# A change to a kernel

A Trainium2 kernel in raw Bass. Each change is traced through the code before it is run; then its result is given, and at the end why.

## The inputs

From the reference program:

~~~python
D_MODEL = 2048
BATCH = 1
SEQ = 256
DEPTH = 2
N_A_LAYERS = DEPTH // 2
N_B_LAYERS = DEPTH - N_A_LAYERS
GLA_HEADS = 4
GLA_QK_DIM = D_MODEL // 2
GLA_V_DIM = D_MODEL
GLA_DK = GLA_QK_DIM // GLA_HEADS
GLA_DV = GLA_V_DIM // GLA_HEADS
GLA_GATE_RANK = 16
GLA_GATE_TAU = 16.0
GLA_CHUNK = 64
GLA_IN_DIM = 2 * GLA_QK_DIM + 2 * GLA_V_DIM + GLA_GATE_RANK
SB_HEADS = 16
SB_HEAD_DIM = D_MODEL // SB_HEADS
SB_DIM = SB_HEADS * SB_HEAD_DIM
SB_Q_BLOCK = 128
D_FF = 4 * D_MODEL
N_MOD = 6
DEEPNORM_ALPHA = (2.0 * DEPTH) ** 0.25
DEEPNORM_BETA = (8.0 * DEPTH) ** -0.25
LN_EPS = 1e-5
RMS_EPS = 1e-5
kernel_name = "yoco_gla_stickbreaking_deepnorm_adaln"
_drawn_inputs = setup_inputs
def setup_inputs(seed: int = 0) -> dict:
    key = jax.random.key(seed)
    ks = jax.random.split(key, 24)
    def nrm(k, shape, std):
        return jax.random.normal(k, shape, jnp.float32) * std
    d = D_MODEL
    gla_col_scale = jnp.concatenate([
        jnp.ones((2 * GLA_QK_DIM,), jnp.float32),
        jnp.full((GLA_V_DIM,), DEEPNORM_BETA, jnp.float32),
        jnp.ones((GLA_V_DIM + GLA_GATE_RANK,), jnp.float32)])
    kv_col_scale = jnp.concatenate([
        jnp.ones((SB_DIM,), jnp.float32), jnp.full((SB_DIM,), DEEPNORM_BETA, jnp.float32)])
    return {
        "x": nrm(ks[0], (BATCH, SEQ, d), 1.0),
        "c": nrm(ks[1], (BATCH, d), 1.0),
        "ada_w": nrm(ks[2], (DEPTH, d, N_MOD * d), 0.1 * d ** -0.5),
        "ada_b": nrm(ks[3], (DEPTH, N_MOD * d), 0.01),
        "ln_g": 1.0 + nrm(ks[4], (DEPTH, 2, d), 0.02),
        "ln_b": nrm(ks[5], (DEPTH, 2, d), 0.02),
        "gla_w_in": nrm(ks[6], (N_A_LAYERS, d, GLA_IN_DIM), d ** -0.5) * gla_col_scale,
        "gla_w_gate_up": nrm(ks[7], (N_A_LAYERS, GLA_GATE_RANK, GLA_QK_DIM), GLA_GATE_RANK ** -0.5),
        "gla_b_gate": nrm(ks[8], (N_A_LAYERS, GLA_QK_DIM), 0.5),
        "gla_norm_g": 1.0 + nrm(ks[9], (N_A_LAYERS, GLA_DV), 0.02),
        "gla_w_out": nrm(ks[10], (N_A_LAYERS, GLA_V_DIM, d), DEEPNORM_BETA * GLA_V_DIM ** -0.5),
        "kv_ada_w": nrm(ks[11], (d, 2 * d), 0.1 * d ** -0.5),
        "kv_ada_b": nrm(ks[12], (2 * d,), 0.01),
        "w_kv": nrm(ks[13], (d, 2 * SB_DIM), d ** -0.5) * kv_col_scale,
        "sb_w_q": nrm(ks[14], (N_B_LAYERS, d, SB_DIM), d ** -0.5),
        "sb_w_out": nrm(ks[15], (N_B_LAYERS, SB_DIM, d), DEEPNORM_BETA * SB_DIM ** -0.5),
        "mlp_w1": nrm(ks[16], (DEPTH, d, D_FF), d ** -0.5),
        "mlp_b1": nrm(ks[17], (DEPTH, D_FF), 0.02),
        "mlp_w2": nrm(ks[18], (DEPTH, D_FF, d), DEEPNORM_BETA * D_FF ** -0.5),
        "mlp_b2": nrm(ks[19], (DEPTH, d), 0.02),
    }
def setup_inputs(seed=0):
    import zlib
    import numpy as np
    out = dict(_drawn_inputs(seed))
    spreads = {}
    factors = {'ada_b': 4.379,
     'gla_norm_g': 25.36,
     'kv_ada_w': 4.094,
     'kv_ada_b': 25.624,
     'mlp_b1': 4.353,
     'mlp_b2': 2.965}
    for name, (base, spread) in spreads.items():
        noise = np.random.default_rng([zlib.crc32(name.encode()), seed]).standard_normal(out[name].shape)
        drawn = base * np.exp(spread * noise) if base else spread * noise
        out[name] = __import__('jax').numpy.asarray(drawn.astype(out[name].dtype))
    for name, factor in factors.items():
        out[name] = (out[name] * factor).astype(out[name].dtype)
    return out
~~~

## The kernel

This version passes the check below. Parts that the changes do not touch are left out, as marked.

~~~python
import concourse.bass as bass
import numpy as np
from concourse import mybir
from collections import defaultdict
from contextlib import ExitStack
P = 128
D = 2048
SEQ = 256
TOK = SEQ // P
KT = D // P
FF = 4 * D
RANK = 16
TAU = 16.0
CHUNK = 64
# ... lines 15 to 19 left out
SB_H = 16
DH = D // SB_H
ALPHA = 4.0 ** 0.25
EPS = 1e-5
TW = 1024
SW = 512
# ... lines 26 to 60 left out
Z_AT = [T0["ak"] + 15 + 6 * p for p in range(SB_H // 2)]
HEAD_AT = [T0["av"] + 8 * (p // 2) + 12 + p % 2 for p in range(SB_H // 2)]
# ... lines 63 to 67 left out
def build_kernel(nc, tiles, mods, c_t, x_rows, mod_b, ln_t, b1_t, bg_t, w_gl, wgu, normg_t, ln_rows, b2_rows, out):
# ... lines 69 to 71 left out
    with ctx:
        def sb(name, shape, dt=F32):
            return ctx.enter_context(nc.sbuf_tensor(name, shape, dt))
        def sem(name):
            return ctx.enter_context(nc.semaphore(name))
        raw = sb("raw", [P, RING, TW])
        w_hi = sb("w_hi", [P, RING, TW], F32R)
        w_lo = sb("w_lo", [P, RING, TW], F32R)
        mod_w = sb("mod_w", [P, 2, D])
        cs = sb("cs", [P, D])
        X = sb("X", [P, TOK, D])
        h_hi = sb("h_hi", [P, KT, SEQ], F32R)
        h_lo = sb("h_lo", [P, KT, SEQ], F32R)
        R = sb("R", [P, 8 * D])
        G = sb("G", [P, D])
# ... lines 87 to 94 stand in the diff
        mod_t = sb("mod_t", [P, N_MODT])
        mod_bt = sb("mod_bt", [P, N_MODT])
        lnt = sb("lnt", [P, 4 * 2 * KT])
        b1t = sb("b1t", [P, 2 * FF // P])
        bgt = sb("bgt", [P, GJ])
        normg = sb("normg", [P, GLA_DV // P])
        coef = sb("coef", [P, 4, KT])
        coef2 = sb("coef2", [P, 4, KT])
        c_col = sb("c_col", [P, 2, KT])
        g_col = sb("g_col", [P, KT])
        stats = sb("stats", [P, TOK, 4, 6])
        mv = sb("mv", [P, TOK, 2])
        rstd = sb("rstd", [P, 8])
        ssq = sb("ssq", [P, 8])
        eps = sb("eps", [P, 1])
        ps = ctx.enter_context(nc.psum_tensor("ps", [P, 8, 512], F32))
# ... lines 111 to 116 left out
        SC = R[:, kk_at[NCH]:kk_at[NCH] + D].rearrange("p (h s t) -> p h s t", h=GLA_H, s=TOK)
# ... lines 118 to 120 left out
        glT = S[0:RANK, TW:TW + SEQ]
# ... lines 122 to 124 left out
        decay = sb("decay", [P, GJ, NCH])
        kT = R[:, 0:2 * D].rearrange("p (h t) -> p h t", h=SB_H)
        aV = R[:, 2 * D:4 * D].rearrange("p (a d) -> p a d", a=TOK)
        qT = R[:, 4 * D:6 * D].rearrange("p (h t) -> p h t", h=SB_H)
        ZW = SEQ + P
        wk = [[R[:, 6 * D + (2 * a + b) * 2 * ZW:6 * D + (2 * a + b + 1) * 2 * ZW].rearrange("p (h c) -> p h c", h=2)
# ... lines 131 to 135 left out
        raw_loaded = [sem(f"raw_loaded{i}") for i in range(RING)]
        mod_loaded = [sem(f"mod_loaded{i}") for i in range(2)]
        c_loaded, x_loaded, setup_loaded = sem("c_loaded"), sem("x_loaded"), sem("setup_loaded")
        ln_loaded, b2_loaded, out_stored = sem("ln_loaded"), sem("b2_loaded"), sem("out_stored")
        lead_loaded = [sem(f"lead_loaded{i}") for i in range(LEAD_BUFS)]
        consts_made, sc_cleared = sem("consts_made"), sem("sc_cleared")
        c_diag, c_spread, diag_made = sem("c_diag"), sem("c_spread"), sem("diag_made")
        mod_b_loaded, gl_loaded = sem("mod_b_loaded"), sem("gl_loaded")
        xt_copied, lead_coef, gl_done = sem("xt_copied"), sem("lead_coef"), sem("gl_done")
        hi_ready, lo_ready, tile_used, mod_done = sem("hi_ready"), sem("lo_ready"), sem("tile_used"), sem("mod_done")
        c_ln, c_log, c_sig, cs_ready = sem("c_ln"), sem("c_log"), sem("c_sig"), sem("cs_ready")
        coef_ready, xn_ready, x_updated = sem("coef_ready"), sem("xn_ready"), sem("x_updated")
        h_turned, h_full, h_hi_ready, h_lo_ready = (sem(n) for n in ("h_turned", "h_full", "h_hi_ready", "h_lo_ready"))
        rows_copied, blocks_turned = sem("rows_copied"), sem("blocks_turned")
        turned_act, turned_dve, squared = sem("turned_act"), sem("turned_dve"), sem("squared")
        src_hi, src_lo = sem("src_hi"), sem("src_lo")
        g_made, g_spread, g_copied = sem("g_made"), sem("g_spread"), sem("g_copied")
        var_ready, rstd_ready = sem("var_ready"), sem("rstd_ready")
        act_step, dve_step = sem("act_step"), sem("dve_step")
        gl_copied, gate_done, gate_sum = sem("gl_copied"), sem("gate_done"), sem("gate_sum")
        gate_ln, bc_ready, decay_ready = sem("gate_ln"), sem("bc_ready"), sem("decay_ready")
# ... lines 157 to 164 stand in the diff
            return {H_GLAO: 6 + pr % 2, H_KV: 4 + pr % 2}.get(occ, 4 + pr % 4)
        HALF_AT = {2 * i: i for i in range(HALF_BODY_MODS)}
        def mod_positions(per_body):
            return {j: i for i, j in enumerate(MOD_AT[per_body])}
        CONSTS, SETUP = 11, 80
        GATE_BANK = [4, 2, 4, 2]
        HALF_END = [[T0[n] + k * (h + 1) for h in range(2)] for n, k in (("go", 16), ("d0", 64), ("ao", 16), ("d1", 64))]
        LN_LOADS = [32, 64, 96, 128]
        @block.sync
        def _(sp):
# ... lines 175 to 213 left out
            for half in range(2):
                for tok in range(TOK):
                    cols = slice(half * TW, (half + 1) * TW)
                    sp.wait_ge(x_updated, 3 + TOK * half + tok + 1)
                    sp.dma_start(out[tok * P:(tok + 1) * P, cols], X[:, tok, cols]).then_inc(out_stored, 16)
            sp.wait_ge(out_stored, 16 * 2 * TOK)
        @block.gpsimd
        def _(pool):
            nc.gpsimd.memset(ident[:], 0.0).then_inc(diag_made, 1)
            nc.gpsimd.memset(ones[:], 1.0).then_inc(diag_made, 1)
            pool.wait_ge(diag_made, 2)
            nc.gpsimd.affine_select(out=ident[:], in_=ident[:], compare_op=ALU.not_equal, fill=1.0, base=0,
                                    pattern=[[-1, P]], channel_multiplier=1).then_inc(diag_made, 1)
# ... lines 227 to 246 stand in the diff
            nc.gpsimd.memset(SC, 0.0).then_inc(sc_cleared, 1)
            def load_rows(l):
                pool.dma_start(Bg[l], ln_rows[l, 0, :, :]).then_inc(ln_loaded, 16)
                pool.dma_start(Bb[l], ln_rows[l, 1, :, :]).then_inc(ln_loaded, 16)
            def load_b2(layer):
                pool.wait_ge(squared, 16 * (layer + 1))
                pool.dma_start(S[:], b2_rows[layer, :, :]).then_inc(b2_loaded, 16)
# ... lines 254 to 258 left out
            pool.wait_ge(a_exp, SB_H // 2)
# ... lines 260 to 264 left out
        def _(act):
            steps = [0]
            def link(ins):
                steps[0] += 1
                ins.then_inc(act_step, 1)
                act.wait_ge(act_step, steps[0])
# ... lines 271 to 288 left out
                def f():
                    act.wait_ge(tile_used, done)
                    if s is not None:
                        act.wait_ge(blocks_turned, s)
                    nc.scalar.activation(dst, ps[:, 2 * par:2 * par + 2, :], ACT.Copy).then_inc(rows_copied, 1)
# ... lines 294 to 296 left out
            def relu(s, i, layer, first=False):
                def f():
                    act.wait_ge(blocks_turned, s + 1)
                    if not (first and layer == 0):
                        act.wait_ge(squared, 16 * layer + i)
                    for blk in range(4):
                        col = 64 * layer + 4 * i + blk
                        ins = nc.scalar.activation(turned_buf[:, blk * SEQ:(blk + 1) * SEQ], ps[:, 6 + blk // 2, (blk % 2) * SEQ:(blk % 2 + 1) * SEQ],
                                                   ACT.Relu, bias=b1t[:, bass.ds(col, 1)])
                    ins.then_inc(turned_act, 1)
                return f
            def keep_turned(s, dst, scale=1.0):
                def f():
                    act.wait_ge(blocks_turned, s + 1)
                    nc.scalar.activation(dst, ps[:, 6:8, :].rearrange("p a n -> p (a n)"), ACT.Copy, scale=scale)\
                      .then_inc(turned_act, 1)
# ... lines 313 to 335 left out
                def f():
                    h_full_pair(occ, pr, co)
                    h_split_pair(occ, pr, used)
# ... lines 339 to 346 left out
            def gate_rows(occ, r):
                def f():
                    bank = GATE_BANK[occ]
                    if occ == 0:
                        act.wait_ge(blocks_turned, N_GLA_TURNED)
                    act.wait_ge(g_spread, 2 * occ + r + 1)
                    nc.scalar.activation(G[:, r * TW:(r + 1) * TW], ps[:, bank:bank + 2, :].rearrange("p a n -> p (a n)"), ACT.Copy)\
                      .then_inc(g_copied, 1)
                return f
            def norm_scale(occ, t=None):
                for tok in range(TOK):
# ... lines 358 to 361 left out
                    nc.scalar.activation(rstd[:, tok:tok + 1], rstd[:, tok:tok + 1], ACT.Exp, scale=-0.5).then_inc(rstd_ready, 1)
# ... lines 363 to 370 left out
            nc.scalar.activation(c_col[:, 1, :], c_col[:, 1, :], ACT.Exp).then_inc(c_sig, 1)
            act.wait_ge(c_spread, 1)
            nc.scalar.activation(cs[:], ps[:, 0:4, :].rearrange("p a n -> p (a n)"), ACT.Copy).then_inc(cs_ready, 1)
            act.wait_ge(consts_made, CONSTS)
# ... lines 375 to 389 left out
            def gl_out():
                act.wait_ge(gl_done, 1)
                nc.scalar.activation(glT, ps[0:RANK, 6, 0:SEQ], ACT.Copy).then_inc(gl_copied, 1)
# ... lines 393 to 402 left out
            def decays1():
                act.wait_ge(bc_ready, 1)
                nc.scalar.activation(flat(gEq), bc_f, ACT.Exp, scale=1.0 / TAU).then_inc(decay_ready, 1)
                nc.scalar.activation(decay[:], bc_f.rearrange("p (j n t) -> p j n t", j=GJ, t=CHUNK)[:, :, :, CHUNK - 1],
                                     ACT.Exp, scale=1.0 / TAU).then_inc(decay_ready, 1)
            def decays2():
                nc.scalar.activation(flat(gEki), bc_f, ACT.Exp, scale=-1.0 / TAU).then_inc(decay_ready, 1)
            def decays3():
                act.wait_ge(bc_ready, 2)
                nc.scalar.activation(flat(gEks), tmp_f, ACT.Exp, scale=1.0 / TAU).then_inc(decay_ready, 1)
            def v_out(i, dst, t):
                return rows_out(t + ST * (i + 1), i % 2, dst[:, :, i * SW:(i + 1) * SW])
            def scores_out():
                act.wait_ge(scores_done, 1)
                act.wait_ge(sc_cleared, 1)
                nc.scalar.activation(SC[:, :, 0, P:SEQ], ps[:, 4:8, P:SEQ], ACT.Copy).then_inc(scores_copied, 1)
            K, V, RR, O = T0["gq1"], T0["gv"], T0["gr"], T0["go"]
            rows3 = lambda v: v.rearrange("p (a n) -> p a n", a=TOK)
            for j, (bank, dst) in enumerate(((2, gla_rows[1]), (0, gla_rows[0]), (4, gla_rows[2]))):
                def f(j=j, bank=bank, dst=dst):
                    act.wait_ge(tile_used, K - LEAD_TILES + j + 1)
                    nc.scalar.activation(rows3(dst), ps[:, bank:bank + 2, :], ACT.Copy).then_inc(rows_copied, 1)
# ... lines 425 to 436 left out
                def f():
                    act.wait_ge(o_done, h + 1)
                    for tok in range(TOK):
                        link(nc.scalar.activation(o_junk, ps[:, 4 + tok, :], ACT.Square, accum_out=ssq[:, 2 * h + tok:2 * h + tok + 1]))
                return f
            def o_out(h):
                def f():
                    two = slice(2 * h, 2 * h + 2)
                    link(nc.scalar.activation(rstd[:, two], ssq[:, two], ACT.Ln, scale=1.0 / GLA_DV, bias=eps[:]))
                    link(nc.scalar.activation(rstd[:, two], rstd[:, two], ACT.Exp, scale=-0.5))
                    for tok in range(TOK):
                        ins = nc.scalar.activation(gO[:, tok, h * GLA_DV:(h + 1) * GLA_DV], ps[:, 4 + tok, :], ACT.Identity,
                                                   scale=rstd[:, 2 * h + tok:2 * h + tok + 1])
                    ins.then_inc(o_copied, 1)
                return f
            def r_abs(i):
                def f():
                    act.wait_ge(tile_used, RR + ST * (i + 1))
                    if i:
                        act.wait_ge(o_ready, i)
                    else:
                        act.wait_ge(blocks_turned, N_GLA_TURNED)
                    link(nc.scalar.activation(staged(), ps[:, 2 * (i % 2):2 * (i % 2) + 2, :], ACT.Abs))
                return f
            def r_exp(i):
                return lambda: link(nc.scalar.activation(rows_buf, rows_buf, ACT.Exp, scale=-1.0))
            def r_log1p(i):
                return lambda: nc.scalar.activation(rows_buf, rows_buf, ACT.Ln, bias=1.0).then_inc(r_ln, 1)
            def r_gate(i):
                def f():
                    act.wait_ge(r_log, i + 1)
                    nc.scalar.activation(rows_buf, rows_buf, ACT.Exp).then_inc(r_sig, 1)
# ... lines 469 to 481 left out
            def mlp(layer):
# ... lines 483 to 493 left out
                def split_src(kt, slot, m, made):
                    def f():
                        act.wait_ge(tile_used, m)
                        act.wait_ge(squared, 16 * layer + made)
                        nc.scalar.activation(h_hi[:, slot:slot + 2, :], R[:, bass.ds(kt * SEQ, 2 * SEQ)].rearrange("p (a t) -> p a t", a=2),
                                             ACT.Copy).then_inc(src_hi, 1)
# ... lines 500 to 515 left out
            for i in range(8):
                t = Q + 8 * i
                dst, scale = (qT, DH ** -0.5) if i < 4 else (kT, 1.0)
# ... lines 519 to 522 left out
            for pr in range(PAIRS):
                H[Q + 27 + pr].append(h_pair(H_KV, pr, co=coef, used=Q + 24 + pr + 1))
            for i in range(4):
                H[V + 8 * i + 10].append(v_out(i, aV, V))
            def z_part(p):
                def f():
                    if p < 2:
# ... lines 530 to 544 stand in the diff
                    act.wait_ge(head_done, p + 1)
                    nc.scalar.activation(qT[:, 2 * p:2 * p + 2, :], ps[:, 6 + p % 2, :].rearrange("p (a t) -> p a t", a=2), ACT.Copy)\
                      .then_inc(head_kept, 1)
                return f
            def o_split(p):
                def f():
                    act.wait_ge(head_kept, p + 1)
                    act.wait_ge(tile_used, V + 24 + p + 1)
                    nc.scalar.activation(h_hi[:, 2 * p:2 * p + 2, :], qT[:, 2 * p:2 * p + 2, :], ACT.Copy).then_inc(head_hi, 1)
# ... lines 554 to 560 stand in the diff
            for i in range(1, 8):
                body(Q + BODY * i)
            norm_scale(2, T0["u1"])
            mlp(1)
        @block.vector
        def _(dve):
            steps = [0]
            def link(ins):
                steps[0] += 1
                ins.then_inc(dve_step, 1)
                dve.wait_ge(dve_step, steps[0])
            def split_tile(t, slot, first=False):
# ... lines 573 to 575 left out
                nc.vector.tensor_tensor(w_lo[:, slot, :], raw[:, slot, :], w_hi[:, slot, :].bitcast(F32), ALU.subtract)\
                  .then_inc(lo_ready, 1)
            def mod_tile(a, buf, loaded, lap):
                dve.wait_ge(loaded, 16 * lap)
                nc.vector.scalar_tensor_tensor(buf, buf, 1.0, cs[:], ALU.mult, ALU.mult,
# ... lines 581 to 598 left out
            def make_coef(co, scale, shift, ln):
                sc, sh = MOD[scale], MOD[shift]
                dve.wait_ge(mod_done, max(sc, sh) + KT)
                link(nc.vector.tensor_tensor(co[:, 2, :], mod_t[:, sc:sc + KT], mod_bt[:, sc:sc + KT], ALU.add))
                link(nc.vector.tensor_tensor(co[:, 1, :], mod_t[:, sh:sh + KT], mod_bt[:, sh:sh + KT], ALU.add))
                g, b = lnt[:, 2 * ln * KT:(2 * ln + 1) * KT], lnt[:, (2 * ln + 1) * KT:(2 * ln + 2) * KT]
                link(nc.vector.scalar_tensor_tensor(co[:, 3, :], co[:, 2, :], 1.0, b, ALU.add, ALU.mult))
                link(nc.vector.tensor_tensor(co[:, 1, :], co[:, 1, :], co[:, 3, :], ALU.add))
                nc.vector.scalar_tensor_tensor(co[:, 0, :], co[:, 2, :], 1.0, g, ALU.add, ALU.mult).then_inc(coef_ready, 1)
            def h_pair(occ, pr):
                dve.wait_ge(h_hi_ready, PAIRS * occ + pr + 1)
                full = turned_buf[:, (pr % 2) * 512:(pr % 2 + 1) * 512]
                nc.vector.tensor_tensor(h_lo[:, 2 * pr:2 * pr + 2, :], full.rearrange("p (a t) -> p a t", a=2),
                                        h_hi[:, 2 * pr:2 * pr + 2, :].bitcast(F32), ALU.subtract).then_inc(h_lo_ready, 1)
# ... lines 613 to 615 left out
            def gate_column(occ, name):
                g = MOD[name]
                dve.wait_ge(mod_done, g + KT)
                nc.vector.scalar_tensor_tensor(g_col[:], mod_t[:, g:g + KT], 1.0, mod_bt[:, g:g + KT], ALU.add, ALU.add).then_inc(g_made, 1)
            def residual(occ, half, tok, alpha, ns=(0, 1)):
                bank = {(0, 0): 0, (0, 1): 4, (1, 0): 2, (1, 1): 6}[half, tok] + ns[0]
                at, width = half * TW + ns[0] * SW, len(ns) * SW
                cols = slice(at, at + width)
# ... lines 624 to 660 left out
            def update_piece(l, q, mult):
                tok, cols = q // 2, slice((q % 2) * TW, (q % 2 + 1) * TW)
                def f():
                    if q == 0 and mult:
                        dve.wait_ge(ln_loaded, LN_LOADS[l])
                        dve.wait_ge(h_turned, PAIRS * {0: H_M0, 1: H_KV, 2: H_M1}[l] + PAIRS)
                        dve.wait_ge(xn_ready, 4 * (l + 1))
                    row = (Bg if mult else Bb)[l][:, cols]
                    ins = nc.vector.tensor_tensor(X[:, tok, cols], X[:, tok, cols], row, ALU.mult if mult else ALU.add)
                    if q == 3 and not mult:
                        ins.then_inc(x_updated, 1)
                    else:
                        link(ins)
# ... lines 674 to 681 left out
            nc.vector.scalar_tensor_tensor(c_col[:, 1, :], c_col[:, 0, :], 0.0, c_col[:, 1, :], ALU.min, ALU.subtract).then_inc(c_log, 1)
# ... lines 683 to 685 left out
            nc.vector.tensor_tensor(S[:].rearrange("p (j n) -> p j n", n=P), ident[:].unsqueeze(1).to_broadcast([P, KT, P]),
                                    c_col[:, 0, :].unsqueeze(2).to_broadcast([P, KT, P]), ALU.mult).then_inc(c_diag, 1)
# ... lines 688 to 691 left out
            def lead_h(pr):
                dve.wait_ge(h_hi_ready, pr + 1)
                nc.vector.tensor_tensor(h_lo[:, 2 * pr:2 * pr + 2, :], xT[:, 2 * pr:2 * pr + 2, :],
                                        h_hi[:, 2 * pr:2 * pr + 2, :].bitcast(F32), ALU.subtract).then_inc(h_lo_ready, 1)
            def lead_tile(t):
                split_tile(t, t % RING, first=t < RING)
            for pr in range(PAIRS + 1):
# ... lines 699 to 705 left out
                if pr < PAIRS:
# ... lines 707 to 709 left out
                    nc.vector.tensor_tensor(coef[:, 1, kts], mod_t[:, a + 2:a + 4], mod_bt[:, a + 2:a + 4], ALU.add).then_inc(lead_coef, 1)
            g3 = lambda v: v.rearrange("p (j t) -> p j t", j=GJ)
            chunks = lambda v: v.rearrange("p (c t) -> p c t", t=CHUNK)
            def gate_logits():
                dve.wait_ge(gate_done, 1)
                dve.wait_ge(setup_loaded, SETUP)
                nc.vector.tensor_tensor(g3(bc_f), ps[:, 4:8, :].rearrange("p a (b t) -> p (a b) t", b=2),
                                        bgt[:].unsqueeze(2).to_broadcast([P, GJ, SEQ]), ALU.add).then_inc(gate_sum, 1)
# ... lines 718 to 721 left out
            def running_sums():
                nc.vector.tensor_tensor_scan(bc_f, reset_f, tmp_f, 0.0, ALU.mult, ALU.add).then_inc(bc_ready, 1)
            def sums_to_end():
                dve.wait_ge(bc_ready, 1)
                nc.vector.tensor_tensor(chunks(tmp_f), chunks(bc_f)[:, :, CHUNK - 1:CHUNK].to_broadcast([P, GJ * NCH, CHUNK]),
                                        chunks(bc_f), ALU.subtract).then_inc(bc_ready, 1)
            def gla_keys(i):
                def f():
                    dve.wait_ge(blocks_turned, i + 1)
                    dve.wait_ge(decay_ready, 4)
                    turned = ps[:, 6:8, :].rearrange("p a (b t) -> p (a b) t", b=2)
                    js = slice(4 * i, 4 * i + 4)
                    for n in range(NCH):
                        c = slice(n * CHUNK, (n + 1) * CHUNK)
                        ins = nc.vector.tensor_tensor(KK[n][:, js, c], turned[:, :, c], gEki[:, js, c], ALU.mult)
                        if n + 1 < NCH:
                            ins = nc.vector.tensor_tensor(KK[n + 1][:, js, c], turned[:, :, c], gEks[:, js, c], ALU.mult)
                    ins.then_inc(turned_dve, 1)
# ... lines 740 to 747 left out
                def f():
                    dve.wait_ge(blocks_turned, 2 + i + 1)
                    turned = ps[:, 6:8, :].rearrange("p a n -> p (a n)")
                    js = slice(4 * i, 4 * i + 4)
                    nc.vector.scalar_tensor_tensor(gqd[:, js, :].rearrange("p j t -> p (j t)"), turned, GLA_DK ** -0.5,
                                                   gEq[:, js, :].rearrange("p j t -> p (j t)"), ALU.mult, ALU.mult)\
                      .then_inc(turned_dve, 1)
                return f
            def scores_masked_out():
                dve.wait_ge(scores_copied, 1)
                for st in range(TOK):
# ... lines 759 to 762 left out
                    ins = nc.vector.tensor_tensor(SC[:, :, st, st * P + CHUNK:(st + 1) * P], ps[:, 4:8, hi],
# ... lines 764 to 772 left out
            def r_logit(i):
                def f():
                    rows = rows_buf.rearrange("p (a n) -> p a n", a=TOK)
                    dve.wait_ge(r_ln, i + 1)
                    nc.vector.scalar_tensor_tensor(rows, r_rows(i), 0.0, rows, ALU.min, ALU.subtract).then_inc(r_log, 1)
                return f
            def r_times_sig(i):
                def f():
                    rows = rows_buf.rearrange("p (a n) -> p a n", a=TOK)
                    dve.wait_ge(r_sig, i + 1)
                    nc.vector.tensor_tensor(rows, r_rows(i), rows, ALU.mult).then_inc(r_taken, 1)
                return f
            def o_gate(i):
                def f():
                    o = gO[:, :, i * SW:(i + 1) * SW]
                    dve.wait_ge(r_taken, i + 1)
                    dve.wait_ge(o_copied, i + 1)
                    nc.vector.tensor_tensor(o, o, rows_buf.rearrange("p (a n) -> p a n", a=TOK), ALU.mult).then_inc(o_ready, 1)
# ... lines 791 to 805 left out
            def mlp(layer):
                up, down, s, l = T0[f"u{layer}"], T0[f"d{layer}"], TURNED0[f"u{layer}"], 2 * layer
                def square(i):
                    def f():
                        dve.wait_ge(turned_act, s - N_GLA_TURNED + i + 1)
                        nc.vector.tensor_tensor(R[:, bass.ds(i * TW, TW)], turned_buf, turned_buf, ALU.mult).then_inc(squared, 1)
# ... lines 812 to 823 left out
                def split_src(kt, slot, m, made):
                    def f():
                        dve.wait_ge(src_hi, m)
                        dve.wait_ge(squared, 16 * layer + made)
                        nc.vector.tensor_tensor(h_lo[:, slot:slot + 2, :], R[:, bass.ds(kt * SEQ, 2 * SEQ)].rearrange("p (a t) -> p a t", a=2),
                                                h_hi[:, slot:slot + 2, :].bitcast(F32), ALU.subtract).then_inc(src_lo, 1)
                    return f
                def bias_rows():
# ... lines 832 to 834 left out
                    link(nc.vector.tensor_tensor(S[:], S[:], G[:], ALU.mult))
                def add_bias(tok):
                    return lambda: link(nc.vector.scalar_tensor_tensor(X[:, tok, :], X[:, tok, :], ALPHA, S[:], ALU.mult, ALU.add))
# ... lines 838 to 853 left out
            h_start(H_Q, Q)
            H[Q + 17].append(lambda: gate_column(2, "g_a1"))
            for pr in range(PAIRS):
                H[Q + 28 + pr].append(lambda pr=pr: h_pair(H_KV, pr))
            update_hooks(1, K + 5)
            def z_part(p):
                def f():
# ... lines 861 to 876 stand in the diff
                    dve.wait_ge(head_hi, p + 1)
                    nc.vector.tensor_tensor(h_lo[:, 2 * p:2 * p + 2, :], qT[:, 2 * p:2 * p + 2, :],
                                            h_hi[:, 2 * p:2 * p + 2, :].bitcast(F32), ALU.subtract).then_inc(head_lo, 1)
# ... lines 880 to 886 stand in the diff
            run(Q, skip=PRE)
            for i in range(1, 8):
                run(Q + BODY * i)
            make_coef(coef, "sc_m1", "sh_m1", 2)
            normalise(2, ALPHA, T0["u1"], H_M1)
            mlp(1)
            last_parts(3, 1.0)
            dve.wait_ge(ln_loaded, LN_LOADS[3])
            for half in range(2):
                cols = slice(half * TW, (half + 1) * TW)
                for tok in range(TOK):
                    x = X[:, tok, cols]
                    dve.wait_ge(var_ready, 6 + tok + 1)
                    link(nc.vector.scalar_tensor_tensor(x, x, mv[:, tok, 0:1], Bg[3][:, cols], ALU.subtract, ALU.mult))
                    dve.wait_ge(rstd_ready, 6 + tok + 1)
                    nc.vector.scalar_tensor_tensor(x, x, rstd[:, tok:tok + 1], Bb[3][:, cols], ALU.mult, ALU.add).then_inc(x_updated, 1)
        @block.tensor
        def _(pe):
            mm = nc.tensor.matmul
            def times_hi(dst, kt, tok, slot, c, start, more=False):
                toks = slice(tok * P, (tok + 1) * P)
                mm(dst, h_hi[:, kt, toks], w_hi[:, slot, c], start=start, stop=False, skip_group_check=more)
                return mm(dst, h_lo[:, kt, toks], w_hi[:, slot, c], start=False, stop=False, skip_group_check=more)
            def times_lo(dst, kt, tok, slot, c, stop, more=False):
                return mm(dst, h_hi[:, kt, tok * P:(tok + 1) * P], w_lo[:, slot, c], start=False, stop=stop, skip_group_check=more)
            def stripe_tile(t, j, par, inputs=None, slot=None, bank=None):
# ... lines 913 to 916 left out
                bank = 2 * par if bank is None else bank
                parts = [(2 * (j % ST) + i, tok, slice(i * SW, (i + 1) * SW)) for i in range(2) for tok in range(TOK)]
                for kt, tok, c in parts:
                    times_hi(ps[:, bank + tok, :], kt, tok, slot, c, kt == 0, more=True)
                pe.wait_ge(lo_ready, t + 1)
                for kt, tok, c in parts:
                    last = times_lo(ps[:, bank + tok, :], kt, tok, slot, c, kt == KT - 1, more=True)
                last.then_inc(tile_used, 1)
# ... lines 925 to 932 left out
            def turn(u, s, freed, rows=rows_buf):
                def f():
                    pe.wait_ge(rows_copied, u + 1)
                    for sm, v in freed:
                        pe.wait_ge(sm, v)
                    for blk in range(4):
                        for tok in range(TOK):
                            o = (blk % 2) * SEQ + tok * P
                            last = nc.tensor.transpose(ps[:, 6 + blk // 2, o:o + P],
                                                       rows[:, tok * SW + blk * P:tok * SW + (blk + 1) * P], ident[:])
                    last.then_inc(blocks_turned, 1)
                return f
            def turn_pair(occ, pr, src, bufs=4):
# ... lines 946 to 949 left out
                for i in range(2):
                    kt = 2 * pr + i
                    for tok in range(TOK):
                        last = nc.tensor.transpose(ps[:, h_bank(occ, pr), i * SEQ + tok * P:i * SEQ + (tok + 1) * P],
                                                   src[:, tok, kt * P:(kt + 1) * P], ident[:])
                last.then_inc(h_turned, 1)
            def turn_normed(occ, pr, l):
                def f():
                    pe.wait_ge(xn_ready, 4 * l + pr // 2 + 1)
                    turn_pair(occ, pr, X)
# ... lines 960 to 964 left out
            def gate_spread(occ, r):
                def f():
                    pe.wait_ge(g_made, occ + 1)
                    if r:
                        pe.wait_ge(g_copied, 2 * occ + 1)
                    for i in range(8):
                        kt = 8 * r + i
                        last = nc.tensor.transpose(ps[:, GATE_BANK[occ] + i // 4, (i % 4) * P:(i % 4 + 1) * P],
                                                   g_col[:, kt:kt + 1].to_broadcast([P, P]), ident[:])
                    last.then_inc(g_spread, 1)
# ... lines 975 to 1002 left out
            for n in range(4):
                last = mm(ps[:, n, :], ones[:], S[:, n * SW:(n + 1) * SW], start=True, stop=True)
            last.then_inc(c_spread, 1)
            pe.wait_ge(x_loaded, 16)
            pe.wait_ge(consts_made, CONSTS)
# ... lines 1008 to 1011 left out
            for pr in range(PAIRS):
                pe.wait_ge(h_lo_ready, pr + 1)
                for kt in (2 * pr, 2 * pr + 1):
                    c = slice(kt * RANK, (kt + 1) * RANK)
                    last = mm(ps[0:RANK, 6, 0:SEQ], gl_w[:, c], xT[:, kt, :], start=kt == 0, stop=kt == KT - 1)
                if pr == PAIRS - 1:
                    last.then_inc(gl_done, 1)
# ... lines 1019 to 1021 left out
            def gates():
# ... lines 1023 to 1025 left out
                for j in range(GJ):
                    last = mm(ps[:, 4 + j // 2, (j % 2) * SEQ:(j % 2 + 1) * SEQ], wgu_f[:, j * P:(j + 1) * P], glT, start=True, stop=True)
                last.then_inc(gate_done, 1)
            def scores():
                pe.wait_ge(turned_dve, 4)
                for h in range(GLA_H):
                    for n in range(NCH):
                        for st in range(n // 2 + 1):
                            m = min(P, CHUNK * (n + 1) - st * P)
                            for j in (2 * h, 2 * h + 1):
                                last = mm(ps[0:m, 4 + h, st * SEQ + n * CHUNK:st * SEQ + (n + 1) * CHUNK],
                                          KK[n][:, j, st * P:st * P + m], gqd[:, j, n * CHUNK:(n + 1) * CHUNK],
                                          start=j % 2 == 0, stop=j % 2 == 1)
                last.then_inc(scores_done, 1)
            def o_head(h):
                def f():
                    if h == 0:
                        pe.wait_ge(scores_copied, 1)
                        pe.wait_ge(scores_masked, 1)
                        pe.wait_ge(rows_copied, STRIPE0["gv"] + 4)
                    else:
                        pe.wait_ge(o_copied, h)
                        pe.wait_ge(g_copied, min(h, 2))
                    for tok in range(TOK):
                        for st in range(tok + 1):
                            last = mm(ps[:, 4 + tok, :], SC[:, h, st, tok * P:(tok + 1) * P],
                                      gV[:, st, h * GLA_DV:(h + 1) * GLA_DV], start=st == 0, stop=st == tok)
                    last.then_inc(o_done, 1)
                return f
            def gate_spread_after(occ, r, sm, v):
                def f():
                    pe.wait_ge(sm, v)
                    gate_spread(occ, r)()
                return f
            def turn_o(pr):
                def f():
                    pe.wait_ge(o_ready, pr // 2 + 1)
                    turn_pair(H_GLAO, pr, gO, bufs=2)
# ... lines 1064 to 1097 left out
            wide(O + 16, 1, True, narrow, last=True)
            def mlp(layer):
# ... lines 1100 to 1111 left out
                for half in range(2):
# ... lines 1113 to 1125 left out
                    if half == 1:
                        wide(t + 3 * BODY, half, False, src(3), {}, last=True)
# ... lines 1128 to 1137 left out
                def f():
                    if pr == 0:
                        pe.wait_ge(g_copied, 6)
                    turn_pair(H_KV, pr, X, bufs=2)
                return f
            for pr in range(PAIRS):
                H[Q + 24 + pr].append(turn_kv(pr))
            def z_part(p):
# ... lines 1146 to 1170 stand in the diff
                    pe.wait_ge(a_exp, p + 1)
                    pe.wait_ge(rows_copied, STRIPE0["av"] + p // 2 + 1)
                    pe.wait_ge(turned_act, TURNED0["ak"] + 4 - N_GLA_TURNED)
                    if p >= 2:
                        pe.wait_ge(head_kept, p - 1)
                    for i in range(2):
                        h = 2 * p + i
                        c = slice(h * DH, (h + 1) * DH)
                        mm(ps[:, 6 + p % 2, i * SEQ:(i + 1) * SEQ], aV[:, 0, c], qT[:, h, :], start=True, stop=False)
                        last = mm(ps[:, 6 + p % 2, i * SEQ + P:(i + 1) * SEQ], aV[:, 1, c], kT[:, h, 0:P], start=False, stop=True)
                    last.then_inc(head_done, 1)
# ... lines 1182 to 1188 stand in the diff
            heads = lambda j: (head_lo, j // 2 + 1)
            pe.wait_ge(rows_copied, STRIPE0["av"] + 3)
            pe.wait_ge(logit_ready, SB_H // 2)
            wide(O, 0, True, heads)
            pe.wait_ge(rows_copied, STRIPE0["av"] + 4)
            pe.wait_ge(head_kept, SB_H // 2)
            wide(O + 16, 1, True, heads, last=True)
            mlp(1)
def _stripes(w):
    n = w.shape[1] // SW
    return w.reshape(ST, 2, P, n, SW).transpose(3, 0, 2, 1, 4).reshape(n * ST, P, TW)
def _halves(w):
    k = w.shape[0] // P
# ... lines 1202 to 1237 left out
def kernel(**inputs):
# ... lines 1239 to 1246 left out
    args.append(nc.dram_tensor("out", (SEQ, D), mybir.dt.float32, kind="ExternalOutput").ap())
    build_kernel(nc, *args)
    r = _run(nc, [arrays], core_ids=[0])
    return r.results[0]["out"].reshape(1, SEQ, D)
~~~

## The check

Each version is built for the chip and then run in the instruction-level simulator with its race detector on. The run must end, and the outputs must be finite and agree with the reference within bounds. A version can fail by a data race, a semaphore race, a deadlock, NaN or inf, wrong values, a read of memory that it has not written, or a refusal by the build. The simulator fills memory that was never written with NaN and refuses most reads of bytes that still belong to an earlier tile.

## Change 1, to the kernel above

~~~diff
--- before.py
+++ after.py
@@ -87,8 +87,7 @@
         S = sb("S", [P, D])
         ident = sb("ident", [P, P])
         ones = sb("ones", [P, P])
-        neg_ones = sb("neg_ones", [P, P])
-        neg_later = sb("neg_later", [P, P])
+        keep_sum = sb("keep_sum", [P, 2 * (SEQ + P)], BF16)
         incl = sb("incl", [P, P])
         mask_bf = sb("mask_bf", [P, P], BF16)
         ident_bf = sb("ident_bf", [P, P], BF16)
@@ -157,8 +156,8 @@
         scores_done, scores_copied, scores_masked = sem("scores_done"), sem("scores_copied"), sem("scores_masked")
         r_ln, r_log, r_sig, part_done = sem("r_ln"), sem("r_log"), sem("r_sig"), sem("part_done")
         o_done, o_copied, r_taken, o_ready = sem("o_done"), sem("o_copied"), sem("r_taken"), sem("o_ready")
-        z_done, z_ln, sp_ready, later_done, logit_ready, a_exp, head_done, head_kept, head_hi, head_lo = (
-            sem(n) for n in ("z_done", "z_ln", "sp_ready", "later_done", "logit_ready", "a_exp",
+        z_done, z_ln, sp_ready, logit_ready, a_turned, a_exp, head_done, head_kept, head_hi, head_lo = (
+            sem(n) for n in ("z_done", "z_ln", "sp_ready", "logit_ready", "a_turned", "a_exp",
                              "head_done", "head_kept", "head_hi", "head_lo"))
         block = ctx.enter_context(nc.Block())
         def h_bank(occ, pr):
@@ -227,20 +226,20 @@
             for dst, src in ((lnt, ln_t), (b1t, b1_t), (bgt, bg_t), (normg, normg_t)):
                 pool.dma_start(dst[:], src).then_inc(setup_loaded, 16)
             pool.dma_start(wgu_f, wgu).then_inc(setup_loaded, 16)
-            nc.gpsimd.memset(neg_ones[:], -1.0).then_inc(consts_made, 1)
-            nc.gpsimd.memset(neg_later[:], -1.0).then_inc(consts_made, 1)
+            nc.gpsimd.memset(keep_sum[:], 1.0).then_inc(consts_made, 1)
             nc.gpsimd.memset(incl[:], 1.0).then_inc(consts_made, 1)
             nc.gpsimd.memset(mask_bf[:], -1e30).then_inc(consts_made, 1)
             nc.gpsimd.memset(eps[:], EPS).then_inc(consts_made, 1)
             nc.gpsimd.memset(reset_f, 1.0).then_inc(consts_made, 1)
-            pool.wait_ge(consts_made, 6)
+            pool.wait_ge(consts_made, 5)
             nc.gpsimd.memset(reset_f.rearrange("p (c t) -> p c t", t=CHUNK)[:, :, 0:1], 0.0).then_inc(consts_made, 1)
-            nc.gpsimd.affine_select(out=neg_later[:], in_=neg_later[:], compare_op=ALU.is_ge, fill=0.0, base=-1,
-                                    pattern=[[-1, P]], channel_multiplier=1).then_inc(consts_made, 1)
+            row_ends = keep_sum[:].rearrange("p (h c) -> p h c", h=2)
+            nc.gpsimd.memset(row_ends[:, :, P - 1:P], 0.0).then_inc(consts_made, 1)
+            nc.gpsimd.memset(row_ends[:, :, ZW - 1:ZW], 0.0).then_inc(consts_made, 1)
             nc.gpsimd.affine_select(out=incl[:], in_=incl[:], compare_op=ALU.is_ge, fill=0.0, base=0,
                                     pattern=[[1, P]], channel_multiplier=-1).then_inc(consts_made, 1)
             nc.gpsimd.affine_select(out=mask_bf[:], in_=mask_bf[:], compare_op=ALU.is_ge, fill=0.0, base=0,
-                                    pattern=[[-1, P]], channel_multiplier=1).then_inc(consts_made, 1)
+                                    pattern=[[1, P]], channel_multiplier=-1).then_inc(consts_made, 1)
             pool.wait_ge(consts_made, 10)
             nc.gpsimd.tensor_copy(ident_bf[:], ident[:]).then_inc(consts_made, 1)
             pool.wait_ge(mod_done, LEAD)
@@ -530,15 +529,14 @@
                         act.wait_ge(x_updated, 2)
                     act.wait_ge(z_done, p + 1)
                     if p >= 2:
-                        act.wait_ge(a_exp, p - 1)
+                        act.wait_ge(logit_ready, p - 1)
                     ln_of_exp(wk[p % 2][0], ps[:, 4:6, 0:ZW], z_ln)
                 return f
             def a_part(p):
                 def f():
-                    act.wait_ge(logit_ready, p + 1)
-                    w1 = wk[p % 2][0]
-                    nc.scalar.activation(qT[:, 2 * p:2 * p + 2, :], w1[:, :, 0:SEQ], ACT.Exp)
-                    nc.scalar.activation(kT[:, 2 * p:2 * p + 2, 0:P], w1[:, :, SEQ:ZW], ACT.Exp).then_inc(a_exp, 1)
+                    act.wait_ge(a_turned, p + 1)
+                    nc.scalar.activation(qT[:, 2 * p:2 * p + 2, :], ps[:, 4:6, 0:SEQ], ACT.Exp)
+                    nc.scalar.activation(kT[:, 2 * p:2 * p + 2, 0:P], ps[:, 4:6, SEQ:ZW], ACT.Exp).then_inc(a_exp, 1)
                 return f
             def o_part(p):
                 def f():
@@ -554,7 +552,7 @@
                 return f
             for p in range(SB_H // 2):
                 H[Z_AT[p] + 3].append(z_part(p))
-                H[Z_AT[p] + 7].append(a_part(p))
+                H[Z_AT[p] + 8].append(a_part(p))
                 H[HEAD_AT[p] + 3].append(o_part(p))
                 H[HEAD_SPLIT_AT[p]].append(o_split(p))
             body(Q, skip=PRE)
@@ -861,16 +859,16 @@
                     z, w1, w2 = ps[:, 4:6, 0:ZW], wk[p % 2][0], wk[p % 2][1]
                     dve.wait_ge(z_ln, p + 1)
                     if p >= 2:
-                        dve.wait_ge(sp_ready, p)
-                    nc.vector.scalar_tensor_tensor(w2, z, 0.0, w1, ALU.max, ALU.add)
-                    nc.vector.scalar_tensor_tensor(w1, z, 0.0, w1, ALU.min, ALU.subtract).then_inc(sp_ready, 1)
+                        dve.wait_ge(a_turned, p - 1)
+                    nc.vector.scalar_tensor_tensor(w2, z, 0.0, w1, ALU.max, ALU.add).then_inc(sp_ready, 1)
+                    dve.wait_ge(sp_ready, p + 1)
+                    sums, terms = (w.rearrange("p h c -> p (h c)")[:, ::-1] for w in (w1, w2))
+                    link(nc.vector.tensor_tensor_scan(sums, keep_sum[:, ::-1], terms, 0.0, ALU.mult, ALU.add))
                 return f
             def a_part(p):
                 def f():
-                    w1 = wk[p % 2][0]
-                    dve.wait_ge(sp_ready, p + 1)
-                    dve.wait_ge(later_done, p + 1)
-                    nc.vector.tensor_tensor(w1, w1, ps[:, 4:6, 0:ZW], ALU.add).then_inc(logit_ready, 1)
+                    w1, w2 = wk[p % 2]
+                    nc.vector.tensor_tensor(w2, ps[:, 4:6, 0:ZW], w1, ALU.subtract).then_inc(logit_ready, 1)
                 return f
             def o_split(p):
                 def f():
@@ -880,7 +878,7 @@
                 return f
             for p in range(SB_H // 2):
                 H[Z_AT[p] + 4].append(z_part(p))
-                H[Z_AT[p] + 6].append(a_part(p))
+                H[Z_AT[p] + 5].append(a_part(p))
                 H[HEAD_SPLIT_AT[p] + 1].append(o_split(p))
             for j, f in half0(2, ALPHA).items():
                 H[O + 16 + j] += f
@@ -1146,25 +1144,23 @@
                 def f():
                     pe.wait_ge(turned_act, TURNED0["ak"] + p // 2 + 1 - N_GLA_TURNED)
                     if p:
-                        pe.wait_ge(logit_ready, p)
+                        pe.wait_ge(a_exp, p)
                     for i in range(2):
                         h, bank = 2 * p + i, ps[:, 4 + i, :]
-                        mm(bank[:, 0:SEQ], kT[:, h, 0:P], qT[:, h, :], start=True, stop=False)
+                        mm(bank[:, 0:P], qT[:, h, 0:P], kT[:, h, 0:P], start=True, stop=False)
                         mm(bank[:, 0:P], ident_bf[:], mask_bf[:], start=False, stop=True)
-                        mm(bank[:, SEQ:ZW], kT[:, h, P:SEQ], qT[:, h, P:SEQ], start=True, stop=False)
+                        mm(bank[:, P:ZW], qT[:, h, P:SEQ], kT[:, h, :], start=True, stop=False)
                         last = mm(bank[:, SEQ:ZW], ident_bf[:], mask_bf[:], start=False, stop=True)
                     last.then_inc(z_done, 1)
                 return f
-            def later_part(p):
-                def f():
-                    w2 = wk[p % 2][1]
-                    pe.wait_ge(sp_ready, p + 1)
+            def turn_logits(p):
+                def f():
+                    pe.wait_ge(logit_ready, p + 1)
                     for i in range(2):
-                        o = ps[:, 4 + i, :]
-                        mm(o[:, 0:SEQ], neg_later[:], w2[:, i, 0:SEQ], start=True, stop=False)
-                        mm(o[:, P:SEQ], neg_ones[:], w2[:, i, SEQ:ZW], start=False, stop=True)
-                        last = mm(o[:, SEQ:ZW], neg_later[:], w2[:, i, SEQ:ZW], start=True, stop=True)
-                    last.then_inc(later_done, 1)
+                        for blk in range(3):
+                            cols = slice(blk * P, (blk + 1) * P)
+                            last = nc.tensor.transpose(ps[:, 4 + i, cols], wk[p % 2][1][:, i, cols], ident[:])
+                    last.then_inc(a_turned, 1)
                 return f
             def head_part(p):
                 def f():
@@ -1182,7 +1178,7 @@
                 return f
             for p in range(SB_H // 2):
                 H[Z_AT[p]].append(z_part(p))
-                H[Z_AT[p] + 3].append(later_part(p))
+                H[Z_AT[p] + 4].append(turn_logits(p))
                 H[HEAD_AT[p]].append(head_part(p))
             for i in range(6):
                 stripes(Q + BODY * i, u + 2 * i, {0: H_Q, 2: H_KV}.get(i))
~~~

### Trace

1. Hunks in order.
   - Buffers: `neg_ones` and `neg_later` go, and `keep_sum` [P, 768] BF16 arrives (1536 bytes against 1024).
   - Semaphores: `later_done` goes, `a_turned` arrives.
   - Pool: new memsets, `consts_made` counts, and a flipped `mask_bf`.
   - ACT: `z_part` waits on `logit_ready`. `a_part` waits on `a_turned`, reads PSUM banks 4:6, and moves to `Z_AT+8`.
   - DVE: a reversed scan replaces `w1`'s log-sigmoid. `a_part` subtracts into `w2` at `Z_AT+5`.
   - PE: `z_part` puts queries on partitions and waits on `a_exp`. `turn_logits` at `Z_AT+4` replaces `later_part`.

2. Constants. The new memsets give keep 1, incl 2, mask 3, eps 4, reset 5, then `wait_ge(consts_made, 5)`. Next come reset column 6, two row ends 7 and 8, incl 9 and mask 10, then wait 10 and `ident_bf` 11. `CONSTS` is 11, so it agrees. The DVE read of `keep_sum` follows PE's `consts_made` wait through `z_done` and `z_ln`. Growth is 512 bytes per partition.

3. Mask. Is the direction right for queries on partitions? The old layout kept -1e30 where s - t >= 0, with key s on partitions. The new one has free index k and partition q, and keeps it where k - q >= 0. The same pairs are masked. The banks hold q0k0 in 0:128 and q1 against k0, k1 in 128:384. The masks go on 0:128 and 256:384, the diagonal blocks. The second `start=True` clears the bank's bits, but the first group is already complete. The last mask matmul finds its columns' bits set by the matmul before it and adds.

4. Scan arithmetic. The reversed walk starts at h=1, c=383 with keep 0 and sums down to c=128. It resets at c=127, sums to 0, then resets again at h=0, c=383. This is the inclusive sum over later keys in each query row. The old logit was logsigmoid(z) minus the strictly later softplus terms. Since logsigmoid(z) = z - softplus(z), `z - w1` is the same quantity. Masked entries have softplus 0 and logit -1e30, which stays finite, and Exp gives 0. The operands are one fp32 stream and one bf16 stream in SBUF, all starting at partition 0. The subtract has one PSUM input, which is allowed.

5. DVE order. `w2` is written with `sp_ready` and waited at p+1 before the scan reads it. The scan is linked, so it completes before `a_part` reads `w1` and rewrites `w2`. For p=2, `a_turned >= 1` covers PE's read of wk[0]'s `w2` for pair 0. On ACT, `logit_ready >= 1` covers DVE's last read of that `w1`. For p=7 the values are 6 and 6, again pair 5. These buffers close.

6. Transposes. Each pair turns three [128,128] fp32 blocks per head after `logit_ready >= p+1`. By then DVE has read z, and ACT's earlier z read is behind `z_ln`. The result is k0q0, k0q1, k1q1, which matches `qT[..., 0:256]` and `kT[..., 0:128]` in `head_part`. `z_part(p)` on PE now waits `a_exp >= p`, so the next pair cannot overwrite banks 4:6 under ACT's Exp.

7. Deadlock? PE at `Z_AT[p]` waits for ACT's hook at `Z_AT[p-1]+8 = Z_AT[p]+2`. Printed ACT hooks trail the PE work they need: `v_out` at V+8i+10 needs only tiles through V+8i+7. `RING` and some hooks are left out; nothing printed closes a cycle.

8. Who uses banks 4 and 5 after pair 7? `residual` gives (half 0, tok 1) bank 4, with `ns` (0,1) covering 4 and 5. `wide(O, 0, True, heads)` is therefore the accumulation that fills banks 0, 1, 4 and 5. The lines in front of it are `pe.wait_ge(rows_copied, STRIPE0["av"] + 3)` and `pe.wait_ge(logit_ready, SB_H // 2)`, and the diff leaves both alone. In the old code `logit_ready` 8 marked the last read of banks 4:6, DVE's add. Now it comes before two further uses: PE's `turn_logits(7)` and ACT's Exp from `ps[:, 4:6, ...]`, which ends with `a_exp` 8.

9. Does another wait cover it? Six bodies of 16 tiles follow Q for q, k and v, so O = Q+96. With `ak` = Q+32, `Z_AT[7]` = ak+57 = O-7. `turn_logits(7)` stands at O-3 in PE's program, before `wide`, so those writes are in PE order. ACT's `a_part(7)` is hooked at O+1. `head_part(7)`, which waits `a_exp >= 8`, is at `HEAD_AT[7]` = av+37 = O+5, after `wide` has begun. `head_part(6)` at O+4 needs only `a_exp` 7, and `z_part(7)` also gave only 7.

10. The remaining candidates. `heads(0)` waits `head_lo >= 1`, which comes from head pair 0's split, and nothing printed makes that follow pair 7's Exp. `rows_copied` av+3 comes from `v_out(2)` at V+26 = O-6, before ACT's hook at O+1. The `v_out(3)` and `head_kept` 8 waits in front of `wide(O + 16, 1, ...)` guard only half 1. A weight-ready count for tile O concerns a split at ACT's position O, ahead of O+1. The body of `wide` is left out, but its bank map is fixed by `residual` and by the very `logit_ready` wait placed before it.

11. PE's first output matmuls of half 0 therefore write banks 4 and 5 with no order against ACT's Exp of pair 7 in the same banks and all quadrants. The Trainium skill's PSUM page calls a TensorE write beside a ScalarE read in one bank and quadrant a collision, and wants a semaphore guard by bank. If PE wins, pair 7's weights are also overwritten, but the missing order exists on every schedule.

12. Weighing. The algebra, mask, constants, `w1`/`w2` reuse and pair-to-pair bank reuse hold. The fault is the stale `logit_ready` 8 guard before `wide(O, 0, ...)`, where the last reader of banks 4:6 now signals `a_exp` 8. The forecast is a data race on PSUM banks 4 and 5. A deadlock from hidden hook positions is a lesser possibility.

Verdict before the run: it fails with a data race (chance of passing: 10 in 100).

### Result

The version failed with a data race.

~~~text
PsumBankConflict: PSUM bank conflict (core 0): PE WRITE(ps) and the earlier Activation READ(ps) both use PSUM bank 4, partitions 0-31, and nothing orders them: the earlier instruction is Activation instruction #900 and engine PE is only synchronized with Activation instructions through #895.
Prior Instruction I-4190 : ACT Activation out=[dt.float32@R_set+3584:[[16384, 128], [256, 2], [1, 128]]] in=[dt.float32@ps_set+2304:[[4096, 128], [512, 2], [1, 128]], 0, 1, 0] func=ActivationFunctionType.Exp  update:S[a_exp]++1
Current Instruction I-14562 :  PE Matmult out=[dt.float32@ps_set+2048:[[4096, 128], [1, 512]]] in=[dt.float32r@w_hi_set:[[4096, 128], [1, 512]], dt.float32r@h_hi_set+128:[[4096, 128], [1, 128]]] start_tensor_calc=True stop_tensor_calc=False tile_size=(128, 128) tile_position=(0, 0) 
~~~

## Trying a fix

Steps 8 to 11 found this fault. In the message, I-4190 reads `ps_set+2304`, bank 4 column 256, and writes `R_set+3584`, kT head 14: pair 7's second Exp. I-14562 opens bank 4 for `wide(O, 0, ...)`. The guard must count `a_exp` to 8.

~~~diff
--- before.py
+++ after.py
@@ -1185,5 +1185,5 @@
             heads = lambda j: (head_lo, j // 2 + 1)
             pe.wait_ge(rows_copied, STRIPE0["av"] + 3)
-            pe.wait_ge(logit_ready, SB_H // 2)
+            pe.wait_ge(a_exp, SB_H // 2)
             wide(O, 0, True, heads)
             pe.wait_ge(rows_copied, STRIPE0["av"] + 4)
~~~

`a_exp` 8 follows both of ACT's reads for pair 7, and implies `a_turned` 8 and `logit_ready` 8, so banks 4 and 5 are free when PE opens them. PE at O now needs ACT's hook at O+1. That is no further ahead of the last finished tile than `z_part` already needs, so a deadlock is unlikely. The remaining risk is a left-out hook or wrong values that the race hid. Chance of passing: 87 in 100.

The patched version passed the check.

The run confirms that waiting for `a_exp` 8 removes the race and brings no deadlock or wrong values in the simulator; the patched version was not run on a chip. The patch cures the fault and keeps the whole change. It gives up a possible overlap: PE's matmuls of tile O into banks 0 and 1 now also wait for pair 7's Exps. The printed code shows no other place to mend.

## Why change 1 failed

Two engines on one PSUM bank and quadrant need a semaphore between them: the rule comes from the message and the PSUM page. Before the change ACT's Exp read `w1` in SBUF and DVE's add was the last reader of banks 4:6, so `logit_ready` 8 really did close them. A chip could be harmed: a collision gives error 1004 and wrong reads, and a PE write that lands first replaces the logits.

The trace in hindsight. The forecast was right. Steps 8 and 9 decided it and hold. Their positions rest on left-out tables, as does step 10's weight-ready argument; the message confirms that no earlier wait covers the Exp. The body of `wide` was also left out, and the bank 4 write confirms the map taken from `residual`. The patched version keeps the mask, reversed scan and transposes of steps 2 to 6, so those close for the simulator, and step 7's deadlock doubt closes too, even with the stronger wait.

To carry over. When a change moves the last read of a PSUM bank to another engine, recheck every wait that used the old reader's semaphore, including the one before the next phase that reuses the bank after the loop's last pair.
